# A change to a kernel

A Trainium2 kernel in Tile for eight cores. Each change is traced through the code before it is run; then its result is given, and at the end why.

## The reference

~~~python
import jax, jax.numpy as jnp
from jax import lax
import numpy as np
D_MODEL = 1024
BATCH = 1
SEQ = 1024
DEPTH = 2
N_A = DEPTH // 2
N_B = DEPTH - N_A
CHUNK = 64
LEFT_CHUNKS = 8
BAND = (LEFT_CHUNKS + 1) * CHUNK
PAD = LEFT_CHUNKS * CHUNK
D_RNN = D_MODEL
LRU_BLOCKS = 8
LRU_BW = D_RNN // LRU_BLOCKS
CONV_W = 4
LRU_C = 8.0
N_HEADS = 16
HEAD_DIM = D_MODEL // N_HEADS
MAX_REL = 2 * CHUNK
MIN_REL = -(CHUNK - 1)
NREL = MAX_REL - MIN_REL + 1
D_FF = 4 * D_MODEL
EPS = 1e-6
kernel_name = 'yoco_rglru_chunk_relbias_hybrid'
def rmsnorm(x, g):
    xf = x.astype(jnp.float32)
    y = xf * lax.rsqrt(jnp.mean(xf * xf, axis=-1, keepdims=True) + EPS)
    return (y * g.astype(jnp.float32)).astype(x.dtype)
def causal_depthwise_conv(x, w, b):
    s = x.shape[1]
    xp = jnp.pad(x, ((0, 0), (CONV_W - 1, 0), (0, 0)))
    out = b + xp[:, 0:s] * w[0]
    for k in range(1, CONV_W):
        out = out + xp[:, k:k + s] * w[k]
    return out
def rg_lru(x, w_gate, b_gate, lam):
    bsz, s, _ = x.shape
    xf = x.astype(jnp.float32)
    xb = xf.reshape(bsz, s, LRU_BLOCKS, LRU_BW)
    g = jnp.einsum('bsnd,nde->bsne', xb, w_gate.astype(jnp.float32)) + b_gate.astype(jnp.float32)
    r = jax.nn.sigmoid(g[..., :LRU_BW]).reshape(bsz, s, D_RNN)
    i = jax.nn.sigmoid(g[..., LRU_BW:]).reshape(bsz, s, D_RNN)
    log_a = -LRU_C * r * jax.nn.softplus(-lam.astype(jnp.float32))
    a = jnp.exp(log_a)
    b = jnp.sqrt(-jnp.expm1(2.0 * log_a)) * (i * xf)
    def combine(left, right):
        a1, b1 = left
        a2, b2 = right
        return a1 * a2, a2 * b1 + b2
    _, h = lax.associative_scan(combine, (a, b), axis=1)
    return h.astype(x.dtype)
def recurrent_block(x, w_in, conv_w, conv_b, w_gate, b_gate, lam, w_out):
    u = x @ w_in
    gate, rec = u[..., :D_RNN], u[..., D_RNN:]
    rec = causal_depthwise_conv(rec, conv_w, conv_b)
    h = rg_lru(rec, w_gate, b_gate, lam)
    return (jax.nn.gelu(gate) * h) @ w_out
def shared_kv(x, kv_norm, w_kv, k_norm):
    bsz, s, _ = x.shape
    h = rmsnorm(x, kv_norm)
    kv = (h @ w_kv).reshape(bsz, s, 2, N_HEADS, HEAD_DIM)
    k = rmsnorm(kv[:, :, 0], k_norm)
    v = kv[:, :, 1]
    k = jnp.pad(k.transpose(0, 2, 1, 3), ((0, 0), (0, 0), (PAD, 0), (0, 0)))
    v = jnp.pad(v.transpose(0, 2, 1, 3), ((0, 0), (0, 0), (PAD, 0), (0, 0)))
    return k, v
def chunk_band_attention(q, k_pad, v_pad, rel_bias):
    bsz, s = q.shape[:2]
    nc = s // CHUNK
    qc = q.reshape(bsz, nc, CHUNK, N_HEADS, HEAD_DIM).transpose(1, 0, 3, 2, 4)
    qi = jnp.arange(CHUNK)[:, None]
    kj = jnp.arange(BAND)[None, :]
    dist = qi + PAD - kj
    idx = jnp.clip(dist, MIN_REL, MAX_REL) - MIN_REL
    bias = rel_bias.astype(jnp.float32)[:, idx]
    scale = HEAD_DIM ** -0.5
    def one_chunk(args):
        c, qb = args
        kb = lax.dynamic_slice_in_dim(k_pad, c * CHUNK, BAND, axis=2)
        vb = lax.dynamic_slice_in_dim(v_pad, c * CHUNK, BAND, axis=2)
        sc = jnp.einsum('bhqd,bhkd->bhqk', qb, kb).astype(jnp.float32) * scale + bias
        valid = (c * CHUNK - PAD + jnp.arange(BAND)) >= 0
        sc = jnp.where(valid, sc, -jnp.inf)
        p = jax.nn.softmax(sc, axis=-1).astype(vb.dtype)
        return jnp.einsum('bhqk,bhkd->bhqd', p, vb)
    o = lax.map(one_chunk, (jnp.arange(nc), qc))
    return o.transpose(1, 0, 3, 2, 4).reshape(bsz, s, N_HEADS * HEAD_DIM)
def sqrelu_mlp(x, w_up, w_down):
    return jnp.square(jax.nn.relu(x @ w_up)) @ w_down
def setup_float32(seed: int = 0) -> dict:
    key = jax.random.key(0)
    ks = jax.random.split(key, 24)
    f32 = jnp.float32
    def nrm(k, shape, fan_in):
        return jax.random.normal(k, shape, f32) * (fan_in ** -0.5)
    def gain(k, shape):
        return 1.0 + 0.05 * jax.random.normal(k, shape, f32)
    x = jax.random.normal(ks[0], (BATCH, SEQ, D_MODEL), f32)
    a_norm = gain(ks[1], (N_A, D_MODEL))
    a_w_in = nrm(ks[2], (N_A, D_MODEL, 2 * D_RNN), D_MODEL)
    a_conv_w = nrm(ks[3], (N_A, CONV_W, D_RNN), CONV_W)
    a_conv_b = 0.01 * jax.random.normal(ks[4], (N_A, D_RNN), f32)
    a_w_gate = nrm(ks[5], (N_A, LRU_BLOCKS, LRU_BW, 2 * LRU_BW), LRU_BW)
    a_b_gate = 0.01 * jax.random.normal(ks[6], (N_A, LRU_BLOCKS, 2 * LRU_BW), f32)
    u = jax.random.uniform(ks[7], (N_A, D_RNN), f32, 0.9, 0.999)
    base = u ** (1.0 / LRU_C)
    a_lambda = jnp.log(base) - jnp.log1p(-base)
    a_w_out = nrm(ks[8], (N_A, D_RNN, D_MODEL), D_RNN)
    kv_norm = gain(ks[9], (D_MODEL,))
    w_kv = nrm(ks[10], (D_MODEL, 2 * N_HEADS * HEAD_DIM), D_MODEL)
    k_norm = gain(ks[11], (HEAD_DIM,))
    b_norm = gain(ks[12], (N_B, D_MODEL))
    b_w_q = nrm(ks[13], (N_B, D_MODEL, N_HEADS * HEAD_DIM), D_MODEL)
    b_q_norm = gain(ks[14], (N_B, HEAD_DIM))
    b_rel_bias = 0.1 * jax.random.normal(ks[15], (N_B, N_HEADS, NREL), f32)
    b_w_o = nrm(ks[16], (N_B, N_HEADS * HEAD_DIM, D_MODEL), N_HEADS * HEAD_DIM)
    mlp_norm = gain(ks[17], (DEPTH, D_MODEL))
    w_up = nrm(ks[18], (DEPTH, D_MODEL, D_FF), D_MODEL)
    w_down = nrm(ks[19], (DEPTH, D_FF, D_MODEL), D_FF)
    return {'x': x, 'a_norm': a_norm, 'a_w_in': a_w_in, 'a_conv_w': a_conv_w,
            'a_conv_b': a_conv_b, 'a_w_gate': a_w_gate, 'a_b_gate': a_b_gate,
            'a_lambda': a_lambda, 'a_w_out': a_w_out, 'kv_norm': kv_norm, 'w_kv': w_kv,
            'k_norm': k_norm, 'b_norm': b_norm, 'b_w_q': b_w_q, 'b_q_norm': b_q_norm,
            'b_rel_bias': b_rel_bias, 'b_w_o': b_w_o, 'mlp_norm': mlp_norm,
            'w_up': w_up, 'w_down': w_down}
def reference_float32(x, a_norm, a_w_in, a_conv_w, a_conv_b, a_w_gate, a_b_gate, a_lambda,
              a_w_out, kv_norm, w_kv, k_norm, b_norm, b_w_q, b_q_norm, b_rel_bias,
              b_w_o, mlp_norm, w_up, w_down):
    bsz, s, _ = x.shape
    h = x
    k_pad = None
    v_pad = None
    for l in range(DEPTH):
        if l < N_A:
            h = h + recurrent_block(rmsnorm(h, a_norm[l]), a_w_in[l], a_conv_w[l], a_conv_b[l],
                                    a_w_gate[l], a_b_gate[l], a_lambda[l], a_w_out[l])
        else:
            if l == N_A:
                k_pad, v_pad = shared_kv(h, kv_norm, w_kv, k_norm)
            j = l - N_A
            q = (rmsnorm(h, b_norm[j]) @ b_w_q[j]).reshape(bsz, s, N_HEADS, HEAD_DIM)
            q = rmsnorm(q, b_q_norm[j])
            o = chunk_band_attention(q, k_pad, v_pad, b_rel_bias[j])
            h = h + o @ b_w_o[j]
        h = h + sqrelu_mlp(rmsnorm(h, mlp_norm[l]), w_up[l], w_down[l])
    return h
_drawn_inputs = setup_float32
def setup_float32(seed=0):
    import zlib
    import numpy as np
    out = dict(_drawn_inputs(seed))
    spreads = {}
    factors = {'a_b_gate': 8.0,
     'kv_norm': 5.237,
     'k_norm': 8.0,
     'b_norm': 8.0,
     'b_q_norm': 8.0,
     'b_rel_bias': 8.0}
    for name, (base, spread) in spreads.items():
        noise = np.random.default_rng([zlib.crc32(name.encode()), seed]).standard_normal(out[name].shape)
        drawn = base * np.exp(spread * noise) if base else spread * noise
        out[name] = __import__('jax').numpy.asarray(drawn.astype(out[name].dtype))
    for name, factor in factors.items():
        out[name] = (out[name] * factor).astype(out[name].dtype)
    return out
def setup_inputs():
    return {k: jnp.asarray(v).astype(jnp.bfloat16) for k, v in setup_float32(0).items()}
def reference(**inputs):
    out = reference_float32(**{k: v.astype(jnp.float32) for k, v in inputs.items()})
    return jax.tree.map(lambda v: v.astype(jnp.bfloat16), out)
~~~

## The kernel

This version passes the check below.

~~~python
import numpy as np
import concourse.bass as bass
import concourse.tile as tile
from concourse import mybir
from concourse.kernels.custom_comms.operand import get_peer_info
from concourse.libnrt import ArmIdentity
F32 = mybir.dt.float32
F16 = mybir.dt.float16
BF16 = mybir.dt.bfloat16
ACTF = mybir.ActivationFunctionType
ALU = mybir.AluOpType
AX = mybir.AxisListType
ET = mybir.EngineType
ALL = ("core_a", "core_b", "hbm")
EPS = 1e-6
D = 1024
NK = 8
PIECES = [(256 * i, 256 * i + 256) for i in range(4)]
M_GROUPS = [(0, 1), (2, 3), (4, 5), (6,), (7,)]
HS = 64.0
GROUPS = [list(range(8))]
SET_LNEXP = "natural_log_exp_and_others"
SET_TANH = "exp_and_others"
SET_SQRT = "sqrt_and_others"
SET_GELU = "gelu_apprx_tanh_and_others"
PHYS = {ArmIdentity(k, n=128).logical: ArmIdentity(k, n=128).pa for k in range(128)}
def peer_mask(src, dst):
    return get_peer_info(src, dst).peer_dma_mask
def input_shard_spec():
    return {
        "a_conv_w": (None, None, ALL),
        "a_conv_b": (None, ALL),
        "a_w_gate": (None, ALL, None, None),
        "a_b_gate": (None, ALL, None),
        "a_lambda": (None, ALL),
        "b_rel_bias": (None, ALL, None),
        "w_up": (None, None, "hbm"),
        "w_down": (None, "hbm", None),
    }
def kernel(tc: tile.TileContext, ins: dict, outs: list) -> None:
    nc = tc.nc
    out = outs[0]
    V, S, G, T, Y = nc.vector, nc.scalar, nc.gpsimd, nc.tensor, nc.sync
    eye_d = nc.inline_tensor(np.eye(128, dtype=np.float16), name="eye_const")
    bias_scratch = nc.dram_tensor("bias_scratch", [2, 256], F16)
    with (
        tc.sbuf_pool(name="cst", bufs=1) as cst,
        tc.sbuf_pool(name="wp", bufs=11) as wp,
        tc.sbuf_pool(name="act", bufs=1) as act,
        tc.sbuf_pool(name="wk", bufs=3) as wk,
        tc.psum_pool(name="ps", bufs=1) as ps,
        tc.psum_pool(name="pb", bufs=1) as pb,
        tc.manual_schedule(engines={ET.Activation, ET.DVE, ET.PE}),
    ):
        turn_of = [0, 0, 0]
        def mm1(name="mm1", dt=F32, n=512, tag=None):
            if tag is None:
                tag = ("mm1", "acc")[turn_of[0] % 2]
                turn_of[0] += 1
            return ps.tile([128, n], dt, name=name, tag=tag, bufs=2)
        def mm2(name="mm2", i=None):
            turn_of[1] = turn_of[1] + 1 if i is None else i
            return pb.tile([128, 1024], F32, name=name, offset=4096 * (turn_of[1] % 2))
        def mm_bank(i, name):
            return pb.tile([128, 512], F32, name=name, offset=2048 * i)
        ghT = act.tile([128, 2, 8, 64], F16, name="ghT")
        xAB0 = act.tile([128, 2, 2, NK, 64], F16, name="xAB0")
        xAB1 = act.tile([128, 2, 2, NK, 64], F16, name="xAB1")
        h1 = act.tile([128, NK, 128], F16, name="h1")
        hid = act.tile([128, 2, 16, 128], F16, name="hid")
        prt0 = act.tile([128, 2, 512], F16, name="prt0")
        prt1 = act.tile([128, 2, 512], F16, name="prt1")
        k_all = act.tile([128, 8, 128], F16, name="k_all")
        q_all = act.tile([128, 8, 128], F16, name="q_all")
        v_all = act.tile([128, 8, 128], F16, name="v_all")
        o_all = act.tile([128, 2, 8, 64], F16, name="o_all")
        outg = [act.tile([128, 8, c1 - c0], BF16, name="outg%d" % i) for i, (c0, c1) in enumerate(PIECES)]
        shared = [ghT, xAB0, xAB1, prt0, prt1, k_all, q_all, v_all, o_all] + outg
        xT = wp.tile([128, NK, 512], BF16, name="xT0", tag="w"), wp.tile([128, NK, 512], BF16, name="xT1", tag="w")
        xTo = act.tile([128, NK, 128], BF16, name="xTo")
        pa_cm = tc.sbuf_pool(name="pa", bufs=1)
        pa = pa_cm.__enter__()
        win = pa.tile([128, 2, NK, 128], BF16, name="win")
        w_in = ins["a_w_in"][0].rearrange("(k p) (h n) -> p h k n", p=128, h=2)
        prowA = cst.tile([8, 128], BF16, name="prowA")
        prowC = cst.tile([8, 128], BF16, name="prowC")
        prow2 = cst.tile([34, 128], BF16, name="prow2")
        eye = cst.tile([128, 128], F16, name="eye")
        wg = pa.tile([128, 256], BF16, name="wg")
        rb = cst.tile([2, 192], BF16, name="rb")
        def rows_of(name):
            ap = ins[name]
            if name == "a_conv_w":
                return ap[0]
            if name == "a_b_gate":
                return ap[0, 0].rearrange("(g p) -> g p", p=128)
            if len(ap.shape) == 1:
                return ap.rearrange("(k p) -> k p", p=128)
            return ap.rearrange("l (k p) -> (l k) p", p=128)
        for t in range(4):
            Y.dma_start_transpose(out=xT[t // 2][:, :, 256 * (t % 2):256 * (t % 2) + 256],
                                  in_=ins["x"][0, 256 * t:256 * t + 256, :])
        G.dma_start(out=eye[:], in_=eye_d[:, :])
        G.dma_start(out=prowA[:], in_=rows_of("a_norm"))
        spid = S.partition_id()
        S.dma_start(out=win[:, 1, :, :], in_=w_in[:, 1, :, bass.ds(spid * 128, 128)])
        row = 0
        for name in ("a_conv_w", "a_conv_b", "a_b_gate", "a_lambda"):
            v = rows_of(name)
            G.dma_start(out=prowC[row:row + v.shape[0], :], in_=v)
            row += v.shape[0]
        G.dma_start(out=wg[:], in_=ins["a_w_gate"][0, 0])
        pid = Y.partition_id()
        Y.dma_start(out=win[:, 0, :, :], in_=w_in[:, 0, :, bass.ds(pid * 128, 128)])
        for h in range(2):
            Y.dma_start_transpose(out=xTo[:, :, 64 * h:64 * h + 64], in_=ins["x"][0, bass.ds(pid * 64 + 512 * h, 64), :])
        with tc.collective(
            replica_groups=GROUPS, sems=20, shared_outs=[t[:] for t in shared]
        ) as cc:
            sems = iter(cc.sems)
            def to_rank0(dst, src):
                sem = next(sems)
                for arm in tc.SwitchCoreId([ET.Pool], n=128):
                    rank = arm.logical % 8
                    root = PHYS[arm.logical - rank]
                    if rank:
                        mask = peer_mask(arm.pa, root)
                        cc.remote_dma(dst[:, rank, :], src, remote_sem=sem, pid=root.pnc, routing_id=root.rid,
                                      dma_engine_mask=mask)
                    else:
                        inc = 0
                        for r in range(1, 8):
                            inc += bin(peer_mask(PHYS[arm.logical + r], root)).count("1")
                        cc.wait_inc(sem, inc, acquire=[dst[:, 1:8, :]])
            def all2all(dst, src):
                sem = next(sems)
                inc = cc.remote_dma_broadcast_einops(dst, src, remote_sem=sem, rearrange="R p S f -> S p R f")
                cc.wait_inc(sem, inc, acquire=[dst])
            def to_peer(dst, src):
                sem = next(sems)
                for arm in tc.SwitchCoreId([ET.Pool], n=128):
                    cc.remote_dma(dst, src, remote_sem=sem, pid=arm.pa.pnc ^ 1, routing_id=arm.pa.rid,
                                  dma_engine_mask=0xFFFF)
                cc.wait_inc(sem, 16, acquire=[dst])
            stream = []
            def after(inst, earlier):
                tc.add_manual_dep(inst.ins, earlier.ins.name,
                                  mybir.DependencyInfo(mybir.DependencyClass.Sync, mybir.DependencyReason.DATA),
                                  reason="weights are loaded between the exchanges")
            def piece(t, ap, gate=None):
                i = Y.dma_start(out=t, in_=ap)
                if gate is not None:
                    after(i, gate)
                if len(stream) >= 2:
                    after(i, stream[-2])
                stream.append(i)
            def chunk(name, ap, gate=None):
                t = wp.tile(list(ap.shape), BF16, name=name, tag="w")
                piece(t[:], ap, gate)
                return t
            def chunks(name, aps, gate=None):
                return [chunk("%s%d" % (name, i), a, gate if i == 0 else None) for i, a in enumerate(aps)]
            def rows4(w):
                r = w.rearrange("(c j p) n -> c p j n", p=128, j=4)
                return [r[i] for i in range(r.shape[0])]
            def colsw(w, n=512):
                r = w.rearrange("(k p) n -> p k n", p=128)
                return [r[:, :, n * i:n * i + n] for i in range(w.shape[1] // n)]
            w_out = chunks("wo_a", rows4(ins["a_w_out"][0]))
            up0 = chunks("up0_", colsw(ins["w_up"][0])[0:1])
            row = 0
            for name in ("mlp_norm", "kv_norm", "b_norm"):
                v = rows_of(name)
                G.dma_start(out=prow2[row:row + v.shape[0], :], in_=v)
                row += v.shape[0]
            for v in (ins["k_norm"].rearrange("(o p) -> o p", o=1), ins["b_q_norm"][:, :]):
                for h in range(2):
                    G.dma_start(out=prow2[row:row + 1, 64 * h:64 * h + 64], in_=v)
                row += 1
            G.dma_start(out=rb[:], in_=ins["b_rel_bias"][0])
            epsc = cst.tile([128, 4], F32, name="epsc")
            V.memset(epsc[:, 0:1], EPS)
            V.memset(epsc[:, 1:2], EPS / HS)
            ones = cst.tile([128, 128], F16, name="ones")
            V.memset(ones[:], 1.0)
            onesD = cst.tile([128, 128], BF16, name="onesD")
            V.memset(onesD[:], 1.0 / D)
            bones = cst.tile([128, 128], BF16, name="bones")
            V.memset(bones[:], 0.0)
            V.memset(bones[0:64, 0:64], 1.0)
            V.memset(bones[64:128, 64:128], 1.0)
            rx = cst.tile([2, 256], F16, name="rx")
            V.memset(rx[:], 0.0)
            recp = pa.tile([128, 3 + D], F16, name="recp")
            V.memset(recp[:, 0:3], 0.0)
            winS = pa.tile([128, 2, NK, 128], F16, name="winS")
            cdg = pa.tile([128, 4, 128], BF16, name="cdg")
            gm = pa.tile([128, D], F16, name="gm")
            rsb = pa.tile([128, D], F32, name="rsb")
            cv = pa.tile([128, D], F16, name="cv")
            tr = pa.tile([128, D], F32, name="tr")
            ti = pa.tile([128, D], F32, name="ti")
            aa = pa.tile([128, D], F32, name="aa")
            th = tr
            hh = pa.tile([128, D], F32, name="hh")
            a2 = hh
            gl = pa.tile([128, D], F16, name="gl")
            gh = pa.tile([128, D], F16, name="gh")
            halves = [slice(0, 512), slice(512, 1024)]
            S.preload_act_table_set(SET_LNEXP)
            eyeD = cst.tile([128, 128], F32, name="eyeD")
            V.tensor_scalar(out=eyeD[:], in0=eye[:], scalar1=1.0 / D, scalar2=None, op0=ALU.mult)
            an_b = cst.tile([128, NK], BF16, name="an_b")
            def win_scale(eng, h, k0, k1):
                eng.tensor_tensor(out=winS[:, h, k0:k1], in0=win[:, h, k0:k1],
                                  in1=an_b[:, k0:k1].unsqueeze(2).to_broadcast([128, k1 - k0, 128]), op=ALU.mult)
            def gram(h, p=None, cs_=range(4)):
                p = mm1("gram") if p is None else p
                for c in cs_:
                    cs = slice(128 * c, 128 * c + 128)
                    for k in range(NK):
                        T.matmul(p[:, cs], lhsT=xT[h][:, k, cs], rhs=xT[h][:, k, cs],
                                 start=(k == 0), stop=(k == NK - 1), skip_group_check=True)
                return p
            def gram_diag(h, p):
                V.tensor_tensor(out=gm[:, halves[h]].rearrange("p (c t) -> p c t", c=4),
                                in0=p[:].rearrange("p (c t) -> p c t", c=4),
                                in1=eyeD[:].unsqueeze(1).to_broadcast([128, 4, 128]), op=ALU.mult)
            def row_rstd(h):
                sl = halves[h]
                p = mm1("msq")
                T.matmul(p[:], lhsT=ones[:], rhs=gm[:, sl], start=True, stop=True)
                S.activation(out=rsb[:, sl], in_=p[:], func=ACTF.Ln, bias=epsc[:, 0:1])
                S.activation(out=rsb[:, sl], in_=rsb[:, sl], func=ACTF.Exp, scale=-0.5)
            def proj_in(p, h, part, ks):
                for k in ks:
                    T.matmul(p[:], lhsT=winS[:, part, k, :], rhs=xT[h][:, k, :], start=(k == 0), stop=(k == NK - 1))
            def rec_evac(h, p, a=0, w=512):
                V.tensor_tensor(out=recp[:, 3 + 512 * h + a:3 + 512 * h + a + w], in0=p[:, a:a + w],
                                in1=rsb[:, 512 * h + a:512 * h + a + w], op=ALU.mult)
            def conv(h, a=0, w=512):
                p = mm1("cv%d" % h)
                s0 = 512 * h + a
                for k in range(4):
                    T.matmul(p[:, 0:w], lhsT=cdg[:, k, :], rhs=recp[:, s0 + k:s0 + k + w],
                             start=(k == 0), stop=(k == 3))
                V.tensor_scalar(out=cv[:, s0:s0 + w], in0=p[:, 0:w], scalar1=cb, scalar2=None, op0=ALU.add)
            def gates(h):
                p = mm2("gt%d" % h)
                for g in range(2):
                    T.matmul(p[:, 512 * g:512 * g + 512], lhsT=wg[:, 128 * g:128 * g + 128], rhs=cv[:, halves[h]],
                             start=True, stop=True)
                return p
            def gate_act(h, pg):
                sl = halves[h]
                S.activation(out=tr[:, sl], in_=pg[:, 0:512], func=ACTF.Tanh, scale=0.5, bias=hbg[:, 0:1])
                S.activation(out=aa[:, sl], in_=tr[:, sl], func=ACTF.Exp, scale=nk4[:], bias=nk4[:])
                S.activation(out=th[:, sl], in_=tr[:, sl], func=ACTF.Tanh, scale=k4[:], bias=k4[:])
                S.activation(out=ti[:, sl], in_=pg[:, 512:1024], func=ACTF.Tanh, scale=0.5, bias=hbg[:, 1:2])
            def decay(h):
                sl = halves[h]
                V.tensor_tensor(out=a2[:, sl], in0=aa[:, sl], in1=aa[:, sl], op=ALU.mult)
                V.scalar_tensor_tensor(out=th[:, sl], in0=a2[:, sl], scalar=1.0, in1=th[:, sl], op0=ALU.add, op1=ALU.mult)
            def drive(h):
                sl = halves[h]
                V.scalar_tensor_tensor(out=ti[:, sl], in0=ti[:, sl], scalar=1.0, in1=cv[:, sl], op0=ALU.add, op1=ALU.mult)
            def warm_up(n):
                p = mm1("warm")
                for _ in range(n):
                    T.matmul(p[:], lhsT=ones[:], rhs=ones[:].unsqueeze(1).to_broadcast([128, 4, 128]), start=True, stop=True)
            warm_up(8)
            g0 = gram(0, None, range(2))
            pp = mm1("ppA")
            T.matmul(pp[:, 0:8], lhsT=prowA[:], rhs=eye[0:8, 0:8], start=True, stop=True)
            V.tensor_copy(out=an_b[:], in_=pp[:, 0:8])
            warm_up(5)
            win_scale(V, 1, 0, 8)
            gram(0, g0, range(2, 4))
            gram_diag(0, g0)
            pp = mm1("ppC")
            T.matmul(pp[:, 0:8], lhsT=prowC[:], rhs=eye[0:8, 0:8], start=True, stop=True)
            pc = cst.tile([128, 8], F32, name="pc")
            V.tensor_copy(out=pc[:], in_=pp[:, 0:8])
            cw, cb, bg, lam = pc[:, 0:4], pc[:, 4:5], pc[:, 5:7], pc[:, 7:8]
            lt = cst.tile([128, 8], F32, name="lt")
            S.activation(out=lt[:, 0:1], in_=lam, func=ACTF.Abs)
            S.activation(out=lt[:, 1:2], in_=lt[:, 0:1], func=ACTF.Exp, scale=-1.0)
            V.tensor_scalar(out=lt[:, 2:3], in0=lt[:, 1:2], scalar1=1.0, scalar2=None, op0=ALU.add)
            S.activation(out=lt[:, 3:4], in_=lt[:, 2:3], func=ACTF.Ln)
            V.tensor_scalar(out=lt[:, 3:4], in0=lt[:, 3:4], scalar1=1e-30, scalar2=None, op0=ALU.add)
            V.tensor_scalar(out=lt[:, 2:3], in0=lt[:, 2:3], scalar1=-1.0, scalar2=1e-30, op0=ALU.add, op1=ALU.add)
            V.reciprocal(out=lt[:, 2:3], in_=lt[:, 2:3])
            V.tensor_tensor(out=lt[:, 3:4], in0=lt[:, 3:4], in1=lt[:, 2:3], op=ALU.mult)
            V.tensor_tensor(out=lt[:, 3:4], in0=lt[:, 3:4], in1=lt[:, 1:2], op=ALU.mult)
            V.tensor_scalar(out=lt[:, 4:5], in0=lam, scalar1=-1.0, scalar2=0.0, op0=ALU.mult, op1=ALU.max)
            V.tensor_tensor(out=lt[:, 4:5], in0=lt[:, 4:5], in1=lt[:, 3:4], op=ALU.add)
            k4 = cst.tile([128, 1], F32, name="k4")
            nk4 = cst.tile([128, 1], F32, name="nk4")
            V.tensor_scalar(out=k4[:], in0=lt[:, 4:5], scalar1=4.0, scalar2=None, op0=ALU.mult)
            V.tensor_scalar(out=nk4[:], in0=lt[:, 4:5], scalar1=-4.0, scalar2=None, op0=ALU.mult)
            r0 = mm1("rec0")
            proj_in(r0, 0, 1, range(0, 5))
            row_rstd(0)
            proj_in(r0, 0, 1, range(5, NK))
            for k in range(4):
                V.tensor_scalar(out=cdg[:, k, :], in0=eye[:], scalar1=cw[:, k:k + 1], scalar2=None, op0=ALU.mult)
            hbg = cst.tile([128, 2], F32, name="hbg")
            V.tensor_scalar(out=hbg[:], in0=bg, scalar1=0.5, scalar2=None, op0=ALU.mult)
            g1 = gram(1)
            rec_evac(0, r0)
            gram_diag(1, g1)
            conv(0)
            win_scale(V, 0, 0, 8)
            row_rstd(1)
            S.preload_act_table_set(SET_TANH)
            r1 = mm1("rec1")
            proj_in(r1, 1, 1, range(0, NK))
            pg0 = gates(0)
            gate_act(0, pg0)
            rec_evac(1, r1, 0, 256)
            rec_evac(1, r1, 256, 256)
            gp0 = mm1("gate0")
            proj_in(gp0, 0, 0, range(0, 1))
            conv(1, 0, 256)
            conv(1, 256, 256)
            proj_in(gp0, 0, 0, range(1, 4))
            pg1 = gates(1)
            proj_in(gp0, 0, 0, range(4, NK))
            gp1 = mm1("gate1")
            proj_in(gp1, 1, 0, range(NK))
            def keep_warm(rhs, n):
                p = mm1("warm")
                for _ in range(n):
                    T.matmul(p[:], lhsT=eye[:], rhs=rhs, start=True, stop=True)
            def gate_in(h, p):
                V.tensor_tensor(out=gl[:, halves[h]], in0=p[:], in1=rsb[:, halves[h]], op=ALU.mult)
            def scan(h):
                sl = halves[h]
                V.tensor_tensor(out=ti[:, sl], in0=th[:, sl], in1=ti[:, sl], op=ALU.mult)
                V.tensor_tensor_scan(out=hh[:, sl], data0=aa[:, sl], data1=ti[:, sl],
                                     initial=0.0 if h == 0 else hcar[:], op0=ALU.mult, op1=ALU.add)
            def sqrt(h):
                S.preload_act_table_set(SET_SQRT)
                S.activation(out=th[:, halves[h]], in_=th[:, halves[h]], func=ACTF.Sqrt, scale=0.25)
                S.preload_act_table_set(SET_GELU)
            def gated(h):
                sl = halves[h]
                S.activation(out=gl[:, sl], in_=gl[:, sl], func=ACTF.Gelu_apprx_tanh)
                c0, c1, c2 = 512 * h, 512 * h + 192, 512 * h + 512
                G.tensor_tensor(out=gh[:, c0:c1], in0=hh[:, c0:c1], in1=gl[:, c0:c1], op=ALU.mult)
                return V.tensor_tensor(out=gh[:, c1:c2], in0=hh[:, c1:c2], in1=gl[:, c1:c2], op=ALU.mult)
            sent = [None]
            def out_proj(w, src, res, dst, xAB, gain, h, eng):
                t = slice(64 * h, 64 * h + 64)
                for g in range(2):
                    ms = slice(4 * g, 4 * g + 4)
                    p = mm1("op")
                    for j in range(4):
                        m = 4 * g + j
                        for s in range(8):
                            T.matmul(p[:, 64 * j:64 * j + 64], lhsT=w[s // 4][:, s % 4, 128 * m:128 * m + 128],
                                     rhs=src[:, h, s, :], start=(s == 0), stop=(s == 7), skip_group_check=True)
                    yield
                    V.tensor_tensor(out=dst[:, ms, t], in0=p[:, 0:256].rearrange("p (m t) -> p m t", m=4),
                                    in1=res[:, ms, t], op=ALU.add)
                    sent[0] = eng.tensor_tensor(out=xAB[:, h, 0, ms, :], in0=dst[:, ms, t],
                                    in1=gain[:, ms].unsqueeze(2).to_broadcast([128, 4, 64]), op=ALU.mult)
                    yield
                to_peer(xAB[:, h, 1].rearrange("p k t -> p (k t)"), xAB[:, h, 0].rearrange("p k t -> p (k t)"))
            def k_outer(p, n, ks, lhsT, rhs, w=128, last=True):
                for i, k in enumerate(ks):
                    for j in range(n):
                        T.matmul(p[:, w * j:w * j + w], lhsT=lhsT(j, k), rhs=rhs(k), start=(i == 0 and j == 0),
                                 stop=(last and i == len(ks) - 1), skip_group_check=True)
            def mlp_up(up, xAB, h, j, r=None, dve=True):
                p = mm1("up")
                n = 2 if r is None else 1
                rs = slice(0, 2) if r is None else slice(r, r + 1)
                k_outer(p, 4, range(NK), lambda f, k: up[j][:, k, 128 * f:128 * f + 128],
                        lambda k: xAB[:, h, rs, k, :], w=64 * n)
                o = hid[:, rs, 4 * j:4 * j + 4, 64 * h:64 * h + 64].rearrange("p r f t -> p f r t")
                r_ = wk.tile([128, 512], F16, name="relu", tag="relu")
                i_ = S.activation(out=r_[:, 0:256 * n], in_=p[:, 0:256 * n], func=ACTF.Relu)
                rv = r_[:, 0:256 * n].rearrange("p (f r t) -> p f r t", f=4, r=n)
                (V if dve else G).tensor_tensor(out=o, in0=rv, in1=rv, op=ALU.mult)
                return i_
            def run(*gens):
                for g in gens:
                    for _ in g:
                        pass
            decay(0)
            drive(0)
            gate_in(0, gp0)
            sqrt(0)
            scan(0)
            hcar = pa.tile([128, 1], F32, name="hcar")
            V.tensor_copy(out=hcar[:], in_=hh[:, 511:512])
            g0_ = gated(0)
            S.preload_act_table_set(SET_TANH)
            pp = mm1("pp2")
            T.matmul(pp[:, 0:34], lhsT=prow2[:], rhs=eye[0:34, 0:34], start=True, stop=True)
            pc2 = cst.tile([128, 34], F32, name="pc2")
            V.tensor_copy(out=pc2[:], in_=pp[:, 0:34])
            kvn, bn, gkq = pc2[:, 16:24], pc2[:, 24:32], pc2[:, 32:34]
            mn = cst.tile([128, 16], F32, name="mn")
            V.tensor_scalar(out=mn[:], in0=pc2[:, 0:16], scalar1=HS ** -0.5, scalar2=None, op0=ALU.mult)
            gate_in(1, gp1)
            gate_act(1, pg1)
            keep_warm(cv[:, 0:512], 9)
            all2all(ghT[:, 0], gh[:, halves[0]].rearrange("p (s t) -> p s t", s=8))
            up0.append(chunk("up0_1", colsw(ins["w_up"][0])[1], g0_))
            w_up2 = colsw(ins["w_up"][0])[2]
            t_up2 = wp.tile(list(w_up2.shape), BF16, name="up0_2", tag="w")
            up0.append(t_up2)
            piece(t_up2[:, 0:4, :], w_up2[:, 0:4, :])
            op0 = out_proj(w_out, ghT, xTo, h1, xAB0, mn, 0, G)
            next(op0)
            next(op0)
            next(op0)
            V.tensor_tensor(out=a2[:, halves[1]], in0=aa[:, halves[1]], in1=aa[:, halves[1]], op=ALU.mult)
            next(op0)
            V.scalar_tensor_tensor(out=th[:, halves[1]], in0=a2[:, halves[1]], scalar=1.0, in1=th[:, halves[1]],
                                   op0=ALU.add, op1=ALU.mult)
            drive(1)
            run(op0)
            piece(t_up2[:, 4:8, :], w_up2[:, 4:8, :], sent[0])
            sqrt(1)
            scan(1)
            g1_ = gated(1)
            S.preload_act_table_set(SET_LNEXP)
            all2all(ghT[:, 1], gh[:, halves[1]].rearrange("p (s t) -> p s t", s=8))
            up0.append(chunk("up0_3", colsw(ins["w_up"][0])[3], g1_))
            pa_cm.__exit__(None, None, None)
            late_cm = tc.sbuf_pool(name="late", bufs=1, reuse_waits="tile")
            late = late_cm.__enter__()
            def gain_mul(m, o, i_, g):
                if m % 2 == 0:
                    S.activation(out=o, in_=i_, func=ACTF.Copy, scale=g)
                else:
                    V.tensor_scalar(out=o, in0=i_, scalar1=g, scalar2=None, op0=ALU.mult)
            def squares(hT, name, eng):
                sq = late.tile([128, NK, 128], BF16, name="sq_" + name, tag="sqh")
                for a, b in ((0, 4), (4, 6), (6, 8)):
                    eng.tensor_tensor(out=sq[:, a:b, :], in0=hT[:, a:b, :], in1=hT[:, a:b, :], op=ALU.mult)
                return sq
            def meansq_row(sq):
                p = mm1("ms")
                for k in range(NK):
                    T.matmul(p[:, 0:128], lhsT=onesD[:], rhs=sq[:, k, :], start=(k == 0), stop=(k == NK - 1))
                return p
            def meansq_col(sq):
                p = mm1("msc")
                for k in range(NK):
                    T.matmul(p[:, 0:1], lhsT=sq[:, k, :], rhs=onesD[:, 0:1], start=(k == 0), stop=(k == NK - 1))
                return p
            def mlp_scale(p, n):
                s = late.tile([128, 128], F32, name="msc", tag="msc")
                S.activation(out=s[:, 0:n], in_=p[:, 0:n], func=ACTF.Ln, scale=1.0 / HS, bias=epsc[:, 1:2])
                S.activation(out=s[:, 0:n], in_=s[:, 0:n], func=ACTF.Exp, scale=-1.0)
                return s
            mlp_up(up0, xAB0, 0, 0, 0)
            mlp_up(up0, xAB0, 0, 1, 0)
            mlp_up(up0, xAB0, 0, 0, 1)
            mlp_up(up0, xAB0, 0, 1, 1)
            run(out_proj(w_out, ghT, xTo, h1, xAB0, mn, 1, V))
            gates_at = {"mlp0": sent[0]}
            sqh = squares(h1, "h1", V)
            mlp_up(up0, xAB0, 0, 2)
            rfar = cst.tile([2, 1], F32, name="rfar")
            V.tensor_copy(out=rfar[:], in_=rb[:, 191:192])
            V.tensor_scalar(out=rx[:, 0:192], in0=rb[:], scalar1=rfar[:], scalar2=None, op0=ALU.subtract)
            G.dma_start(out=bias_scratch[:, :], in_=rx[:])
            brev = cst.tile([128, 192], F16, name="brev")
            for h in range(2):
                src = bias_scratch[h:h + 1, :]
                ov = bass.AP(src.tensor, src.offset, [[1, 64], [1, 192]])
                G.dma_start(out=brev[64 * h:64 * h + 64, :], in_=ov)
            mlp_up(up0, xAB0, 1, 0, 0)
            mlp_up(up0, xAB0, 1, 1, 0)
            st = {}
            st["s"] = mlp_scale(meansq_row(sqh), 128)
            mlp_up(up0, xAB0, 1, 0, 1)
            mlp_up(up0, xAB0, 1, 1, 1)
            mlp_up(up0, xAB0, 1, 2)
            mlp_up(up0, xAB0, 0, 3)
            mlp_up(up0, xAB0, 1, 3)
            dn0 = chunks("dn0_", rows4(ins["w_down"][0]), gates_at["mlp0"])
            wkv = chunks("wkv", colsw(ins["w_kv"]))
            wq = chunks("wq", colsw(ins["b_w_q"][0]))
            wo = chunks("wo_b", rows4(ins["b_w_o"][0]))
            qbd = late.tile([128, 16, 128], F16, name="qbd")
            obd = late.tile([128, 16, 128], F16, name="obd")
            Pbuf = late.tile([128, 6, 640], F16, name="Pbuf")
            for t in (qbd, obd, Pbuf):
                V.memset(t[:], 0.0)
            snd = late.tile([128, 2, 512], F16, name="snd", tag="snd", bufs=2)
            def dn_w(m, f):
                return dn0[f // 4][:, f % 4, 128 * m:128 * m + 128]
            for n in range(2):
                pB = mm1("dnB")
                k_outer(pB, 4, range(16), lambda j, f: dn_w(4 * n + j, f), lambda f: hid[:, 1, f, :])
                S.activation(out=snd[:, n, :], in_=pB[:], func=ACTF.Copy)
                to_peer(prt0[:, n, :], snd[:, n, :])
            hp = late.tile([128, NK, 128], F32, name="hp", tag="hp")
            for n in range(2):
                V.tensor_tensor(out=hp[:, 4 * n:4 * n + 4, :], in0=prt0[:, n, :].rearrange("p (m t) -> p m t", m=4),
                                in1=st["s"][:].unsqueeze(1).to_broadcast([128, 4, 128]), op=ALU.mult)
                V.tensor_tensor(out=hp[:, 4 * n:4 * n + 4, :], in0=hp[:, 4 * n:4 * n + 4, :],
                                in1=h1[:, 4 * n:4 * n + 4, :], op=ALU.add)
            h2 = late.tile([128, NK, 128], F16, name="h2")
            hk = late.tile([128, NK, 128], F16, name="hk")
            hq = late.tile([128, NK, 128], F16, name="hq")
            sc = st["s"]
            for ms in M_GROUPS:
                n = len(ms)
                pA = mm1("dnA")
                for j, m in enumerate(ms):
                    o = pA[:, 128 * j:128 * j + 128]
                    for f in range(16):
                        T.matmul(o, lhsT=dn_w(m, f), rhs=hid[:, 0, f, :], start=(f == 0), stop=(f == 15), skip_group_check=True)
                t = wk.tile([128, 2, 128], F32, name="mo", tag="mo")
                V.tensor_tensor(out=t[:, 0:n, :], in0=pA[:, 0:128 * n].rearrange("p (m t) -> p m t", m=n),
                                in1=sc[:].unsqueeze(1).to_broadcast([128, n, 128]), op=ALU.mult)
                V.tensor_tensor(out=h2[:, ms[0]:ms[0] + n, :], in0=t[:, 0:n, :], in1=hp[:, ms[0]:ms[0] + n, :], op=ALU.add)
                for m in ms:
                    gain_mul(m, hk[:, m, :], h2[:, m, :], kvn[:, m:m + 1])
            for m in range(NK):
                gain_mul(m, hq[:, m, :], h2[:, m, :], bn[:, m:m + 1])
            sq2 = squares(h2, "h2", G)
            Q_PARTS = [(0, 4), (4, 6), (6, 8)]
            def proj_T(hx, w, name, parts, mid):
                ps_ = []
                for i, (m0, m1) in enumerate(parts):
                    p = mm1(name)
                    ps_.append(p)
                    for q in range(4):
                        for k in (2 * q, 2 * q + 1):
                            for m in range(m0, m1):
                                T.matmul(p[:, 128 * (m - m0):128 * (m - m0) + 128],
                                         lhsT=w[m // 4][:, k, 128 * (m % 4):128 * (m % 4) + 128], rhs=hx[:, k, :],
                                         start=(k == 0 and m == m0), stop=(k == NK - 1), skip_group_check=True)
                        mid(i, q, ps_)
                return ps_
            def add_eps(sq, n):
                V.tensor_tensor(out=sq[:], in0=sq[:], in1=ebc[:].unsqueeze(1).to_broadcast([128, n, 128]), op=ALU.add)
            def head_sq(p, name, i, n, eps=False):
                sq = late.tile([128, n, 128], BF16, name="sq" + name, tag="sqn%d" % i)
                S.activation(out=sq[:].rearrange("p s t -> p (s t)"), in_=p[:, 0:128 * n], func=ACTF.Square)
                if eps:
                    add_eps(sq, n)
                return sq
            def head_norm(p, sq, dst, gcol, m0, m1, pe_eps=False):
                n = m1 - m0
                turn_of[2] += 1
                pn = mm_bank(2 + turn_of[2] % 2, "hn")[:, 0:128 * n]
                T.matmul(pn, lhsT=bones[:], rhs=sq[:], start=True, stop=not pe_eps)
                if pe_eps:
                    T.matmul(pn, lhsT=bones[:], rhs=ebc[:].unsqueeze(1).to_broadcast([128, n, 128]), start=False, stop=True)
                r = wk.tile([128, 512], F32, name="hr", tag="hr", bufs=2)
                S.activation(out=r[:, 0:128 * n], in_=pn, func=ACTF.Ln)
                S.activation(out=r[:, 0:128 * n], in_=r[:, 0:128 * n], func=ACTF.Exp, scale=-0.5)
                V.scalar_tensor_tensor(out=dst[:, m0:m1, :].rearrange("p s t -> p (s t)"),
                                       in0=p[:, 0:128 * n], scalar=gk[:, gcol:gcol + 1], in1=r[:, 0:128 * n],
                                       op0=ALU.mult, op1=ALU.mult)
            bias = cst.tile([128, 192], F16, name="bias")
            V.tensor_copy(out=bias[:], in_=brev[:, ::-1])
            eye2 = cst.tile([128, 64], F16, name="eye2")
            V.tensor_tensor(out=eye2[:], in0=eye[:, 0:64], in1=eye[:, 64:128], op=ALU.add)
            gk = cst.tile([128, 2], F32, name="gk")
            V.tensor_scalar(out=gk[:, 0:1], in0=gkq[:, 0:1], scalar1=8.0, scalar2=None, op0=ALU.mult)
            V.tensor_copy(out=gk[:, 1:2], in_=gkq[:, 1:2])
            ks = late.tile([128, 8, 128], F16, name="ks")
            qs = late.tile([128, 8, 128], F16, name="qs")
            vs = late.tile([128, 8, 128], F16, name="vs")
            ebc = late.tile([128, 128], BF16, name="ebc")
            rstd = late.tile([128, 1], F32, name="rstd")
            def spread_q():
                for g in range(4):
                    for h in range(2):
                        (V if g < 2 else G).tensor_copy(
                            out=qbd[64 * h:64 * h + 64, 4 * g:4 * g + 4, 64 * h:64 * h + 64],
                            in_=q_all[64 * h:64 * h + 64, 4 * (g % 2):4 * (g % 2) + 4, 64 * (g // 2):64 * (g // 2) + 64])
            sqk, sqq = [], []
            pm = mm2("ms", 0)
            def row_stats():
                for k in range(NK):
                    T.matmul(pm[:, 0:128], lhsT=onesD[:], rhs=sq2[:, k, :], start=(k == 0), stop=(k == NK - 1))
                for k in range(NK):
                    T.matmul(pm[:, 512:513], lhsT=sq2[:, k, :], rhs=onesD[:, 0:1], start=(k == 0), stop=(k == NK - 1))
                V.tensor_scalar(out=ebc[:], in0=pm[:, 0:128], scalar1=EPS, scalar2=EPS * EPS, op0=ALU.mult, op1=ALU.add)
            def k_mid(n, q, p):
                if q == 3:
                    sqk.append(head_sq(p[n], "k", n, 4, eps=(n == 1)))
                if (n, q) == (1, 1):
                    row_stats()
                    add_eps(sqk[0], 4)
            kp = proj_T(hk, wkv[0:2], "kp", [(0, 4), (4, 8)], k_mid)
            def q_mid(n, q, p):
                if (n, q) in ((0, 0), (0, 2)):
                    head_norm(kp[q // 2], sqk[q // 2], ks, 0, 2 * q, 2 * q + 4)
                    if q == 2:
                        all2all(k_all[:], ks[:])
                if q == 3:
                    sqq.append(head_sq(p[n], "q", n, Q_PARTS[n][1] - Q_PARTS[n][0]))
                if (n, q) == (2, 1):
                    head_norm(p[0], sqq[0], qs, 1, 0, 4, pe_eps=True)
            qp = proj_T(hq, wq, "qp", Q_PARTS, q_mid)
            for n in range(2):
                vp = mm1("vp")
                for k in range(NK):
                    T.matmul(vp[:], lhsT=hk[:, k, :], rhs=wkv[2 + n][:, k, :], start=(k == 0), stop=(k == NK - 1))
                    if (n, k) == (0, 1):
                        head_norm(qp[1], sqq[1], qs, 1, 4, 6, pe_eps=True)
                    if (n, k) == (0, 3):
                        head_norm(qp[2], sqq[2], qs, 1, 6, 8, pe_eps=True)
                        all2all(q_all[:], qs[:])
                        S.activation(out=rstd[:], in_=pm[:, 512:513], func=ACTF.Ln, bias=epsc[:, 0:1])
                        S.activation(out=rstd[:], in_=rstd[:], func=ACTF.Exp, scale=-0.5)
                if n == 1:
                    spread_q()
                S.activation(out=vs[:, 4 * n:4 * n + 4, :].rearrange("p s t -> p (s t)"), in_=vp[:], func=ACTF.Copy,
                             scale=rstd[:])
            all2all(v_all[:], vs[:])
            v2 = late.tile([128, 8, 130], F16, name="v2")
            V.memset(v2[:, :, 128:130], 1.0)
            def spread_v():
                vv = v_all[:].rearrange("p (b j) f -> p j b f", j=2)
                for hf, j, eng in ((0, 0, V), (0, 1, V), (1, 0, G), (1, 1, G)):
                    eng.tensor_copy(out=v2[64 * j:64 * j + 64, 4 * hf:4 * hf + 4, 0:128], in_=vv[64 * hf:64 * hf + 64, j, :, :])
            oT = late.tile([128, 16, 64], F16, name="oT")
            spans = []
            for c in range(16):
                m = c // 2
                bs = max(0, m - 4)
                spans.append((bs, m - bs + 1, (max(0, c - 8) - 2 * bs) * 64, (c + 1 - 2 * bs) * 64))
            O_GROUPS = {0: 3, 3: 3, 6: 2, 8: 3, 11: 3, 14: 2}
            PT_DVE = (0, 1, 2, 3, 5, 7, 9, 11, 13, 14)
            Ps, PTs, ops = {}, {}, {}
            def scores(c):
                bs, nb, lo, hi = spans[c]
                sp = mm_bank(c % 4, "sp") if c < 8 else mm2("sp", c)
                b0 = max(hi - 192, lo)
                half = 64 * (8 - 2 * bs)
                for (x0, x1) in ((lo, min(hi, 512)), (512, hi)):
                    if x1 <= x0:
                        continue
                    y0 = max(x0, b0)
                    parts = [(a, b) for a, b in ((x0, min(x1, half)), (max(x0, half), x1)) if a < b]
                    for i, (a, b) in enumerate(parts):
                        ca, cb_ = 2 * bs + a // 64, 2 * bs + b // 64
                        hf = ca // 8
                        T.matmul(sp[:, a:b], lhsT=qbd[:, c, :], rhs=k_all[:, ca - 8 * hf:cb_ - 8 * hf, 64 * hf:64 * hf + 64],
                                 start=(i == 0), stop=(y0 >= x1 and i == len(parts) - 1), skip_group_check=True)
                    if y0 < x1:
                        T.matmul(sp[:, y0:x1], lhsT=eye[:], rhs=bias[:, 192 - (hi - y0):192 - (hi - x1)],
                                 start=False, stop=True, skip_group_check=True)
                nm = wk.tile([128, 1], F32, name="nm", tag="nm", bufs=4)
                V.tensor_reduce(out=nm[:], in_=sp[:, lo:hi], axis=AX.X, op=ALU.max, negate=True)
                P = Pbuf[:, c // 2 % 2 + (0 if c % 2 == 0 else 2 if c < 9 else 4), :]
                e = S.activation(out=P[:, lo:hi], in_=sp[:, lo:hi], func=ACTF.Exp, bias=nm[:])
                if c == 0:
                    gates_at["attn"] = e
                Ps[c] = P
            def transposes(c):
                bs, nb, lo, hi = spans[c]
                P = Ps[c]
                pt = mm1("pt", F16, 1024, tag="mm1")
                for b in range(nb):
                    T.transpose(pt[:, 128 * b:128 * b + 128], P[:, 128 * b:128 * b + 128], eye[:])
                PT = wk.tile([128, 640], F16, name="PT", tag="PT", bufs=6)
                if c in PT_DVE:
                    V.tensor_copy(out=PT[:, 0:128 * nb], in_=pt[:, 0:128 * nb])
                else:
                    S.activation(out=PT[:, 0:128 * nb], in_=pt[:, 0:128 * nb], func=ACTF.Copy)
                PTs[c] = PT
            def weighted(c):
                bs, nb, lo, hi = spans[c]
                if c in O_GROUPS:
                    ops[0] = mm1("op", tag="acc"), c, O_GROUPS[c]
                op, c0, n = ops[0]
                for b in range(nb):
                    T.matmul(op[:, 129 * (c - c0):129 * (c - c0) + 129], lhsT=PTs[c][:, 128 * b:128 * b + 128],
                             rhs=v2[:, bs + b, 0:129], start=(b == 0), stop=(b == nb - 1), skip_group_check=True)
                if c == c0 + n - 1:
                    ov = op[:, 0:129 * n].rearrange("p (c t) -> p c t", c=n)
                    sm = wk.tile([128, 3], F32, name="sm", tag="sm")
                    V.reciprocal(out=sm[:, 0:n], in_=ov[:, :, 128])
                    for h in range(2):
                        rows = slice(64 * h, 64 * h + 64)
                        V.tensor_tensor(out=obd[rows, c0:c + 1, rows], in0=ov[rows, :, rows],
                                        in1=sm[rows, 0:n].unsqueeze(2).to_broadcast([64, n, 64]), op=ALU.mult)
            def turn(c0, n):
                p = mm1("ot", tag="acc")
                for c in range(n):
                    T.matmul(p[:, 64 * c:64 * c + 64], lhsT=obd[:, c0 + c, :], rhs=eye2[:], start=True, stop=True,
                             skip_group_check=True)
                return S.activation(out=oT[:, c0:c0 + n, :], in_=p[:, 0:64 * n].rearrange("p (c t) -> p c t", c=n), func=ACTF.Copy)
            h3 = h1
            def send_first():
                e = turn(0, 8)
                all2all(o_all[:, 0], oT[:, 0:8, :])
                dn1.append(chunk("dn1_0", w_dn1[0], e))
            dn1, w_dn1 = [], rows4(ins["w_down"][1])
            op1 = out_proj(wo, o_all, h2, h3, xAB1, mn[:, 8:16], 0, V)
            up1 = []
            extra = {
                "loads": lambda: up1.extend(chunks("up1_", colsw(ins["w_up"][1]), gates_at["attn"])),
                "send": send_first,
                "op": lambda: (next(op1), next(op1), next(op1)),
                "op2": lambda: (run(op1), dn1.append(chunk("dn1_1", w_dn1[1], sent[0]))),
                "up0": lambda: mlp_up(up1, xAB1, 0, 0, 0, False),
                "up1": lambda: mlp_up(up1, xAB1, 0, 1, 0, False),
                "v": spread_v,
            }
            ORDER = """S0 loads S1 S2 S3 T0 S4 T1 S5 T2 S6 T3 S7 v T4 S8 W0 W1 T5 W2 S9 T6 W3 W4 S10 T7 W5 S11 T8 W6 S12 T9 W7 S13 T10 W8 send S14 T11 W9 S15 T12 W10 T13 W11 op op2 T14 W12 up0 T15 W13 up1 W14
                       W15"""
            steps = {"S": scores, "T": transposes, "W": weighted}
            for o in ORDER.split():
                if o in extra:
                    extra[o]()
                else:
                    steps[o[0]](int(o[1:]))
            mlp_up(up1, xAB1, 0, 0, 1, False)
            e = turn(8, 8)
            all2all(o_all[:, 1], oT[:, 8:16, :])
            dn1.append(chunk("dn1_2", w_dn1[2], e))
            mlp_up(up1, xAB1, 0, 1, 1)
            mlp_up(up1, xAB1, 0, 2)
            run(out_proj(wo, o_all, h2, h3, xAB1, mn[:, 8:16], 1, V))
            dn1.append(chunk("dn1_3", w_dn1[3], sent[0]))
            sq3 = squares(h3, "h3", V)
            mlp_up(up1, xAB1, 0, 3)
            mlp_up(up1, xAB1, 1, 0, 0)
            mlp_up(up1, xAB1, 1, 1, 0)
            res = late.tile([128, D], F16, name="res")
            st["c"] = mlp_scale(meansq_col(sq3), 1)
            pr = mm2("res")
            for k in range(NK):
                T.matmul(pr[:, 128 * k:128 * k + 128], lhsT=h3[:, k, :], rhs=eye[:], start=True, stop=True,
                         skip_group_check=True)
            S.activation(out=res[:], in_=pr[:], func=ACTF.Copy)
            mlp_up(up1, xAB1, 1, 0, 1)
            mlp_up(up1, xAB1, 1, 1, 1)
            mlp_up(up1, xAB1, 1, 2)
            mlp_up(up1, xAB1, 1, 3)
            snd = late.tile([128, 2, 512], F16, name="snd", tag="snd", bufs=2)
            pBs = [mm1("dnB") for n in range(2)]
            for fs in (range(12), range(12, 16)):
                for n in range(2):
                    for f in fs:
                        T.matmul(pBs[n][:], lhsT=hid[:, 1, f, :], rhs=dn1[f // 4][:, f % 4, 512 * n:512 * n + 512],
                                 start=(f == 0), stop=(f == 15))
            for n in range(2):
                S.activation(out=snd[:, n, :], in_=pBs[n][:], func=ACTF.Copy)
                to_peer(prt1[:, n, :], snd[:, n, :])
            res2 = late.tile([128, NK, 128], F32, name="res2", tag="hp")[:].rearrange("p m t -> p (m t)")
            for n in range(2):
                cs = slice(512 * n, 512 * n + 512)
                V.scalar_tensor_tensor(out=res2[:, cs], in0=prt1[:, n, :], scalar=st["c"][:, 0:1], in1=res[:, cs],
                                       op0=ALU.mult, op1=ALU.add)
            for n, (c0, c1) in enumerate(PIECES):
                p = mm1("dnA")
                w = c1 - c0
                for f in range(16):
                    T.matmul(p[:, 0:w], lhsT=hid[:, 0, f, :], rhs=dn1[f // 4][:, f % 4, c0:c1], start=(f == 0), stop=(f == 15))
                V.scalar_tensor_tensor(out=outg[n][:, 0, :], in0=p[:, 0:w], scalar=st["c"][:, 0:1],
                                       in1=res2[:, c0:c1], op0=ALU.mult, op1=ALU.add)
                to_rank0(outg[n], outg[n][:, 0, :])
                with tc.If(pid == 0):
                    for h in range(2):
                        Y.dma_start(out=out[0][512 * h:512 * h + 512, c0:c1].rearrange("(r p) f -> p r f", p=64),
                                    in_=outg[n][64 * h:64 * h + 64])
            late_cm.__exit__(None, None, None)
~~~

## The check

Each version is built for the chip and then run in the instruction-level simulator with its race detector on. The run must end, and the outputs must be finite and agree with the reference within bounds. A version can fail by a data race, a semaphore race, a deadlock, NaN or inf, wrong values, a read of memory that it has not written, or a refusal by the build. The simulator fills memory that was never written with NaN and refuses most reads of bytes that still belong to an earlier tile. Tile gives a tile its slot at its first write; tiles of one tag take their slots in the order in which the code first writes them, while other ready work may be reordered; a deadlock over slots is found when the kernel is built.

## Change 1, to the kernel above

~~~diff
--- before.py
+++ after.py
@@ -625,7 +625,7 @@
             V.memset(v2[:, :, 128:130], 1.0)
             def spread_v():
                 vv = v_all[:].rearrange("p (b j) f -> p j b f", j=2)
-                for hf, j, eng in ((0, 0, V), (0, 1, V), (1, 0, G), (1, 1, G)):
+                for hf, j, eng in ((0, 0, G), (0, 1, G), (1, 0, G), (1, 1, G)):
                     eng.tensor_copy(out=v2[64 * j:64 * j + 64, 4 * hf:4 * hf + 4, 0:128], in_=vv[64 * hf:64 * hf + 64, j, :, :])
             oT = late.tile([128, 16, 64], F16, name="oT")
             spans = []
@@ -634,7 +634,7 @@
                 bs = max(0, m - 4)
                 spans.append((bs, m - bs + 1, (max(0, c - 8) - 2 * bs) * 64, (c + 1 - 2 * bs) * 64))
             O_GROUPS = {0: 3, 3: 3, 6: 2, 8: 3, 11: 3, 14: 2}
-            PT_DVE = (0, 1, 2, 3, 5, 7, 9, 11, 13, 14)
+            PT_DVE = (0, 1, 2, 3, 5, 7, 10, 13, 14)
             Ps, PTs, ops = {}, {}, {}
             def scores(c):
                 bs, nb, lo, hi = spans[c]
@@ -712,7 +712,7 @@
                 "up1": lambda: mlp_up(up1, xAB1, 0, 1, 0, False),
                 "v": spread_v,
             }
-            ORDER = """S0 loads S1 S2 S3 T0 S4 T1 S5 T2 S6 T3 S7 v T4 S8 W0 W1 T5 W2 S9 T6 W3 W4 S10 T7 W5 S11 T8 W6 S12 T9 W7 S13 T10 W8 send S14 T11 W9 S15 T12 W10 T13 W11 op op2 T14 W12 up0 T15 W13 up1 W14
+            ORDER = """S0 loads S1 S2 S3 T0 S4 T1 S5 T2 S6 T3 S7 v T4 S8 W0 W1 S9 T5 W2 S10 T6 W3 W4 S11 T7 W5 T8 W6 S12 T9 W7 S13 T10 W8 send S14 T11 W9 S15 T12 W10 T13 W11 op op2 T14 W12 up0 T15 W13 up1 W14
                        W15"""
             steps = {"S": scores, "T": transposes, "W": weighted}
             for o in ORDER.split():
~~~

### Trace

1. The hunks.
 - `spread_v`: the quarters (0,0) and (0,1) move from V to G. It touches `v_all` and `v2`, both F16 in SBUF.
 - `PT_DVE`: c = 9 and 11 go to ScalarE, c = 10 to VectorE. It touches `pt` (tag mm1, PSUM) and `PT` (bufs=6).
 - `ORDER`: S9 moves ahead of T5, S10 ahead of T6, S11 ahead of T7; S11 no longer follows W5. It touches the `sp` banks, `nm`, the `Pbuf` rows, and the `pt` and `PT` rings.

2. `spread_v`. Is G legal here? Both operands are SBUF, and the Trainium skill bars GpSimd only from PSUM. The quarter (0,1) reads partitions 0–63 and writes 64–127; the retained (1,0) on G makes the mirror move. The four destinations are disjoint (j picks the partition half, hf the b range). The `V.memset` writes columns 128:130 and the copies columns 0:128. All of W0's reads come after `v` in the text, and Tile generates the semaphores from tile accesses. This closes with placement the only thing changed.

3. `PT_DVE`. PSUM reads of F16 are allowed on both engines ("any dtype, at a multiple of its element size"), and the destination is SBUF. T9 and T11 take the `S.activation` branch, T10 the `V.tensor_copy` branch. Each still sets `PTs[c]`. Nothing else depends on the tuple.

4. PSUM for scores. S0–S7 use bank c % 4. S8 uses offset 0 (banks 0, 1), S9 offset 4096 (banks 2, 3), S10 banks 0, 1, S11 banks 2, 3. Each `sp` is consumed inside its own `scores` call by the max and the Exp. So S10 waits for S8's Exp, which does not depend on T5 or T6. There is no cycle here.

5. The `PT` ring has 6 slots. T6 needs T0's slot, freed by W0; T7 needs W1; T8 needs W2; T9 needs W3. In the new order W0 and W1 precede T5, W2 precedes T6, and W3 and W4 precede T7. The slots are therefore free in code order.

6. The `Pbuf` rows. The line is `P = Pbuf[:, c // 2 % 2 + (0 if c % 2 == 0 else 2 if c < 9 else 4), :]`. By hand:
 - c=0: 0; c=1: 2; c=2: 1; c=3: 3.
 - c=4: 0; c=5: 2; c=6: 1; c=7: 3.
 - c=8: 0; c=9: 4; c=10: 1; c=11: 5.
 - c=12: 0; c=13: 4; c=14: 1; c=15: 5.
 Does each row's earlier transpose precede its next Exp? T4 precedes S8, T8 precedes S12, T9 precedes S13, T10 precedes S14 and T11 precedes S15. S9 and S11 have fresh rows. For row 1, c=6 is followed by c=10, and the new text reads `S10 T6`. The old text had `T6 W3 W4 S10`.

7. Following row 1. `Pbuf` is one tile, not a ring, so no slot wait protects the old contents. S10's `e = S.activation(out=P[:, lo:hi], ...)` is traced before T6's `T.transpose(pt..., P[:, 128 * b...], eye[:])`. Tile records T6 as a reader of S10's write and orders it after. This is no race, but chunk 6's probabilities are gone. Spans: c=6 has bs=0, nb=4, lo=0, hi=448; c=10 has bs=1, lo=0, hi=576. T6 reads columns 0:512, all written by S10.

8. Does the result stay finite? W6 multiplies those 512 columns by `v2`, whose column 128 is the ones column, and `V.reciprocal(out=sm..., in_=ov[:, :, 128])` divides by their sum alone. Chunk 10's row maximum lies over 0:576, so for some rows it sits in 512:576, which T6 omits. The k and q gains are each near 8, and `gk` leaves one overall factor 1/8, so scores have a spread of about 8·8·8/8 = 64. Gaps between the top keys are then commonly near 18. P is F16, whose smallest subnormal is about 6e-8, or exp(-16.6). A row whose best key in 0:512 trails by more than about 17 has all zeros there.

9. Over 128 rows on each of eight cores, about a ninth have the maximum in the last 64 columns, and a good share of those exceed that gap. Dozens of rows should give sum 0, a reciprocal of inf, and then `ov * sm` = 0·inf = NaN in `obd`. `turn` multiplies `obd` by `eye2`, and NaN·0 spreads it, so `all2all` carries it into `out_proj`. Rows without underflow are finite but hold chunk 10's weights on chunk 6's keys.

10. Forecast: hunks one and two hold. `S10` before `T6` certainly destroys chunk 6's probabilities on every schedule. With scores this sharp the truncated denominators reach zero, so NaN or inf is expected first; plain wrong values are the alternative if no row underflows. No race or deadlock was found.

Verdict before the run: it produces NaN or inf (chance of passing: 2 in 100).

### Result

The version produced NaN or inf.

~~~text
concourse.bass_interp.WorkerFailure: Worker process crashed during simulation: 1 (exit code 1), 2 (exit code 1), 3 (exit code 1), 4 (exit code 1), 5 (exit code 1), 6 (exit code 1), 7 (exit code 1), 8 (exit code 1)
Worker 1 raised bass_rust.NonfiniteError: sm_2356 has 320 nonfinite elements, 3.90625%
(The other workers' errors are in this exception's `raised`, and on stderr.)
~~~

## Trying a fix

Steps 7 and 8 found it. `sm_2356` belongs to group 6: 320 nonfinite elements at 3.90625% make 8192, the `[64, 2, 64]` broadcast of `sm`, so five reciprocals are infinite. `S10 T6` in `ORDER` is the fault; `T6` has to come before `S10` on shared row 1.

~~~diff
--- before.py
+++ after.py
@@ -713,5 +713,5 @@
                 "v": spread_v,
             }
-            ORDER = """S0 loads S1 S2 S3 T0 S4 T1 S5 T2 S6 T3 S7 v T4 S8 W0 W1 S9 T5 W2 S10 T6 W3 W4 S11 T7 W5 T8 W6 S12 T9 W7 S13 T10 W8 send S14 T11 W9 S15 T12 W10 T13 W11 op op2 T14 W12 up0 T15 W13 up1 W14
+            ORDER = """S0 loads S1 S2 S3 T0 S4 T1 S5 T2 S6 T3 S7 v T4 S8 W0 W1 S9 T5 W2 T6 S10 W3 W4 S11 T7 W5 T8 W6 S12 T9 W7 S13 T10 W8 send S14 T11 W9 S15 T12 W10 T13 W11 op op2 T14 W12 up0 T15 W13 up1 W14
                        W15"""
             steps = {"S": scores, "T": transposes, "W": weighted}
~~~

T6 now reads row 1 before S10's Exp rewrites it. The other reused rows already have their transpose first, and S9 and S11 take fresh rows 4 and 5. T6 still follows W0, which frees its PT slot, and S10 follows S8, which frees its banks. Every wait of the steps in `ORDER` points to earlier text, so no deadlock is expected from the swap. The remaining risk is the Pool copies in spread_v, whose destinations are disjoint. Chance of passing: 95 in 100.

The patched version passed the check.

The patched version passes, so reading row 1 before S10's Exp rewrites it cures the fault. It gives up only S10's lead over T6. S9 still precedes T5, S11 still precedes T7, and the edits to `spread_v` and `PT_DVE` stay. The row table shows no other place to mend. The failing run's message counts the zero sums in one operand on worker 1 only, and the patched version was not run on a chip.

## Why change 1 failed

The rule comes from the code: a row of `Pbuf` must be transposed before the Exp of the next chunk that uses that row writes it. Only the position of T6 ahead of S10 in `ORDER` protected chunk 6, because Tile orders conflicting accesses to one tile as they are traced and does not keep old data. Of the two groups with n = 2, group 14 is left out: chunks 14 and 15 are transposed from intact rows, where the row's own maximum puts about 1 into the sum.

On a chip the same program order gives chunk 6 the wrong probabilities, so the harm is real; whether inf also appears there is not run.

The trace in hindsight. Steps 6 and 7 decided it, with the row table and the swapped order of T6 and S10; both hold.

Steps 8 and 9 rested partly on an estimate of score spread. The message fits zero sums in five rows of one operand on worker 1. The count over all cores, "Dozens of rows", stays unmeasured. The stop comes at `sm`, before the NaN in `obd` that step 9 followed.

The patched version keeps the edits that steps 2 and 3 cleared and also the earlier S9 and S11, and it passes with them together. No second fault showed.

To carry over. When a software-pipelined order string moves a producer earlier or a reader later, tabulate the hand-indexed buffer rows and check that each row's previous contents are read before the next write. Tile orders such accesses as traced and does not keep the old data of a single tile.
